# A change to a kernel

A Trainium2 kernel in raw Bass. Each change is traced through the code before it is run; then its result is given, and at the end why.

## The inputs

From the reference program:

~~~python
D_MODEL = 2048
BATCH = 1
SEQ = 1024
DEPTH = 1
CHUNK = 64
D_MIX = D_MODEL
RMS_EPS = 1e-6
RWKV_WIDTH = D_MIX // 2
RWKV_HEAD = 64
RWKV_HEADS = RWKV_WIDTH // RWKV_HEAD
DECAY_RANK = max(32, int(round(1.8 * RWKV_WIDTH ** 0.5 / 32)) * 32)
ICLR_RANK = max(32, int(round(1.8 * RWKV_WIDTH ** 0.5 / 32)) * 32)
GATE_RANK = max(32, int(round(0.6 * RWKV_WIDTH ** 0.8 / 32)) * 32)
RWKV_GN_EPS = 64e-5
RWKV_IN = 3 * RWKV_WIDTH + DECAY_RANK + ICLR_RANK + GATE_RANK
ATTN_WIDTH = D_MIX - RWKV_WIDTH
ATTN_HEAD_DIM = 64
ATTN_HEADS = ATTN_WIDTH // ATTN_HEAD_DIM
ATTN_KV_HEADS = max(1, ATTN_HEADS // 8)
WINDOW = 128
WINDOW_CHUNKS = WINDOW // CHUNK
ATTN_IN = ATTN_WIDTH + 2 * ATTN_KV_HEADS * ATTN_HEAD_DIM
IN_TOTAL = RWKV_IN + ATTN_IN
N_GROUPS = 4
EXPERTS_PER_GROUP = 8
N_EXPERTS = N_GROUPS * EXPERTS_PER_GROUP
TOP_K = 2
EXPERT_HIDDEN = D_MODEL // 4
MOE_BLOCK = 128
kernel_name = 'hybrid_rwkv7_swa_sink_hier_moe'
~~~

The reference program's inputs, by name, type and shape:

~~~text
x: float32 [1, 1024, 2048]
norm_mix_g: float32 [1, 2048]
w_in: float32 [1, 2048, 4640]
shift_mu: float32 [1, 3360]
w0: float32 [1, 1024]
w_lora_up: float32 [1, 64, 1024]
a0: float32 [1, 1024]
a_lora_up: float32 [1, 64, 1024]
g_lora_up: float32 [1, 160, 1024]
k_k: float32 [1, 1024]
k_a: float32 [1, 1024]
r_k: float32 [1, 16, 64]
ln_x_g: float32 [1, 1024]
ln_x_b: float32 [1, 1024]
attn_sinks: float32 [1, 16]
w_out: float32 [1, 2048, 2048]
norm_ffn_g: float32 [1, 2048]
router_group_w: float32 [1, 2048, 4]
router_group_b: float32 [1, 4]
router_expert_w: float32 [1, 4, 2048, 8]
router_expert_b: float32 [1, 4, 8]
expert_w_gate: float32 [1, 32, 2048, 512]
expert_w_up: float32 [1, 32, 2048, 512]
expert_w_down: float32 [1, 32, 512, 2048]
norm_final_g: float32 [2048]
~~~

## The kernel

This version passes the check below. Parts that the changes do not touch are left out, as marked.

~~~python
import math
from contextlib import ExitStack
import numpy as np
import concourse.bass as bass
from concourse import mybir
F32 = mybir.dt.float32
F32R = mybir.dt.float32r
I32 = mybir.dt.int32
U32 = mybir.dt.uint32
U8 = mybir.dt.uint8
ALU = mybir.AluOpType
ACT = mybir.ActivationFunctionType
AXX = mybir.AxisListType.X
P = 128
SEQ = 1024
D = 2048
TT = SEQ // P
KT = D // P
HALF = 512
NH = SEQ // HALF
RMS_EPS = 1e-6
HEAD = 64
RW = 1024
RANK_W, RANK_A, RANK_G = 64, 64, 160
RWKV_IN = 3 * RW + RANK_W + RANK_A + RANK_G
AW = 1024
KVW = 128
IN_TOTAL = RWKV_IN + AW + 2 * KVW
PAIRS = RW // P
# ... lines 30 to 42 left out
def project_in(nc, x, norm_g, w_in, zT, ident_d):
    xv = x.rearrange("(t p) d -> p t d", p=P)
    RAW = 3
    with ExitStack() as ctx:
        sb = lambda n, s, d=F32: ctx.enter_context(nc.sbuf_tensor(n, s, d))
        sem = semaphores(nc, ctx)
        hn_hi = sb("hn_hi", [P, KT, SEQ], F32R)
        hn_lo = sb("hn_lo", [P, KT, SEQ], F32R)
        ident = sb("ident_a", [P, P])
# ... lines 52 to 55 left out
        ps = [ctx.enter_context(nc.psum_tensor(f"psA{i}", [P, HALF], F32)) for i in range(8)]
# ... lines 57 to 63 left out
        with ExitStack() as ctx2:
            xt = ctx2.enter_context(nc.sbuf_tensor("xt", [P, TT, D], F32))
            junk = hn_lo[:, 0:D // HALF, HALF:]
            with nc.Block() as block:
# ... lines 68 to 82 left out
                def _(act):
                    def evacuate(h):
                        for k in range(KT):
                            n = h * KT + k
                            act.wait_ge(transposed, n + 1)
                            nc.scalar.activation(hn_hi[:, k, h * HALF:(h + 1) * HALF], ps[n % 4][:, :], ACT.Copy,
                                                 scale=g_col[:, k:k + 1]).then_inc(hi_ready, 1)
# ... lines 90 to 207 left out
LEVELS = 7
BASE = 4
BB = 1 << BASE
QW = 2 * BB
QB = P // QW
DROW = BB * (QW + 1)
# ... lines 214 to 217 left out
GIVEN = 10
KW = 192
Q0 = RWKV_IN
K0, V0 = Q0 + AW, Q0 + AW + KVW
# ... lines 222 to 224 left out
class Count:
    def __init__(self, sem, per_turn):
        self.sem, self.per_turn = sem, per_turn
    def at(self, turn, n):
        return turn * self.per_turn + n
def mix_heads(nc, zT, params, mu_lora, w_up, a_up, g_up, sinks_b, bias_tab, consts, diag, v_rows, yT):
    ident_d, ones_d, sel_d, score_mask_d, level_mask_d = consts
    a_diag, m_diag = diag
    with ExitStack() as ctx:
        sb = lambda n, s, d=F32: ctx.enter_context(nc.sbuf_tensor(n, s, d))
        sem = semaphores(nc, ctx)
        cnt = lambda n, k: Count(sem(n), k)
        ident, ones = sb("ident_b", [P, P]), sb("ones_b", [P, P])
        sel = sb("sel_b", [P, 2])
        score_mask = sb("score_mask", [P, 4 * P], U8)
        level_mask = sb("level_mask", [P, LEVELS - 1 - BASE, 2 * P], U8)
        par_all, par_full = sb("par_all", [P, PAIRS, GIVEN]), sb("par_full", [P, PAIRS, 14])
        par, lnx = sb("par", [P, 14]), sb("lnx", [P, 2])
        mul, oml = sb("mul", [P, 3]), sb("oml", [P, 3])
        z3 = sb("z3", [P, 3, SEQ + 1])
# ... lines 245 to 248 left out
        wa_act, g1_act, g2_act = sb("wa_act", [P, SEQ]), sb("g1_act", [P, SEQ]), sb("g2_act", [32, SEQ])
        wa_w = sb("wa_w", [P, P])
        g1_w, g2_w = sb("g1_w", [P, P]), sb("g2_w", [32, P])
        lw, ac, ER, Lc, La = (sb(n, [P, SEQ]) for n in ("lw", "ac", "ER", "Lc", "La"))
        sq, k2, gT, ynat = (sb(n, [P, SEQ]) for n in ("sq", "k2", "gT", "ynat"))
        bv_buf = sb("bv", [P, 2, SEQ])
        BT, KTt, rrk, rep = ac, k2, lw, sq
        rows_of = lambda turn, i: (k_buf, r_buf)[i][:, turn % 2, :]
# ... lines 257 to 263 stand in the diff
        AD, MT = sb("AD", [P, BB * BB + BB]), sb("MT", [P, BB * BB + BB])
        prod, WT = sb("prod", [P, BB * BB * 2]), sb("WT", [P, BB * BB // 4])
        m_half, m_sum, dec = sb("m_half", [P, TT]), sb("m_sum", [P, TT]), sb("dec", [P, TT])
        nrm, rn, mh = sb("nrm", [P, UNITS]), sb("rn", [P, UNITS]), sb("mh", [P, UNITS])
        RU, Un = sb("RU", [P, P]), sb("Un", [P, P])
        Ss, Sd = sb("Ss", [P, 2, P]), sb("Sd", [P, P])
        st, ag = sb("st", [P, UNITS, 6]), sb("ag", [P, UNITS, 2])
        var, rng_ = sb("var", [P, UNITS]), sb("rng_", [P, UNITS])
        ps = [ctx.enter_context(nc.psum_tensor(f"psB{i}", [P, HALF], F32)) for i in range(5)]
# ... lines 273 to 276 left out
        ps_U = ps[NAT_BANK][:, 3 * P:]
# ... lines 278 to 285 stand in the diff
        bias = sb("bias", [P, 2, KW])
        S, E = sb("S", [P, 2, 2, KW + 1]), sb("E", [P, 2, 2, KW + 1])
# ... lines 288 to 290 left out
        psC = ctx.enter_context(nc.psum_tensor("psC", [P, 3, HALF], F32))
# ... lines 292 to 304 stand in the diff
        sinks_set = sem("sinks_set")
        slot_filled, slot_read = cnt("slot_filled", TT + 4), cnt("slot_read", TT + 4)
        first_masked, sink_set = cnt("first_masked", 1), cnt("sink_set", 1)
        p_done, p_set, o_set, f_set = (cnt(n, TT) for n in ("p_done", "p_set", "o_set", "f_set"))
        o_stored, y_stored = sem("o_stored"), sem("y_stored")
        par_set, lnx_set = cnt("par_set", 1), cnt("lnx_set", 1)
        scaled, mixed = cnt("scaled_b", 3), cnt("mixed", 3)
        lora_done, tanhed = cnt("lora_done", 4), cnt("tanhed", 4)
        gate_done, gated = cnt("gate_done", 2), cnt("gated", 2)
# ... lines 314 to 320 left out
        nat_done, nat_set = cnt("nat_done", TT), cnt("nat_set", TT)
# ... lines 322 to 327 left out
        zero_stored = sem("zero_stored")
# ... lines 329 to 340 left out
        def odd_blocks(a, lev):
            return a.rearrange("p (m two b) -> p m two b", two=2, b=1 << lev)[:, :, 1, :]
        def odd_blocks_of(a, lev):
            return a.rearrange("p u (m two b) -> p u m two b", two=2, b=1 << lev)[:, :, :, 1, :]
        def packed(a, lev):
            return a.rearrange("p (u m b) -> p u m b", u=8, b=1 << lev)
        def wait(eng, c, turn, n):
            eng.wait_ge(c.sem, c.at(turn, n))
        hs = lambda h: slice(h * HEAD, (h + 1) * HEAD)
# ... lines 350 to 451 left out
                body(turn, first=turn == 0, last=turn == PAIRS - 1)
# ... lines 453 to 469 stand in the diff
                    sp.dma_start(wa_w[64:128, :], a_up[:, cols]).then_inc(wa_loaded.sem, 16)
                def load_g(turn):
                    cols = bass.ds(turn * P, P)
                    sp.dma_start(g1_w[:, :], g_up[0:P, cols]).then_inc(g_loaded.sem, 16)
                    sp.dma_start(g2_w[:, :], g_up[P:RANK_G, cols]).then_inc(g_loaded.sem, 16)
                def load_q(turn):
                    sp.dma_start(qT[:, :], zT[bass.ds(Q0 + turn * P, P), :]).then_inc(q_loaded.sem, 16)
                    for h in range(2):
                        sp.dma_start(kT[hs(h), HEAD:], zT[bass.ds(K0 + turn // GROUP_PAIRS * HEAD, HEAD), :]).then_inc(q_loaded.sem, 16)
                    sp.dma_start(bias[:, :, :].rearrange("p h k -> p (h k)"), bias_tab[:, bass.ds(turn * 2 * KW, 2 * KW)]).then_inc(q_loaded.sem, 16)
# ... lines 480 to 487 left out
                def take_blocks(turn):
                    wait(sp, a_set, turn, 4)
                    for b in range(QB):
                        at = slice(b * QW, (b + 1) * QW)
                        sp.dma_start(quarter(a_diag, b), SC[at, :, 0, at]).then_inc(diag_saved.sem, 16)
                    wait(sp, diag_saved, turn, 16 * QB)
                    sp.dma_start(AD[:, 0:BB * BB].rearrange("r (i c) -> r i c", c=BB), corners(a_diag)).then_inc(diag_out.sem, 16)
                def return_blocks(turn):
                    wait(sp, inv_step, turn, 18)
                    sp.dma_start(corners(m_diag), prod[:, 0:BB * BB].rearrange("r (i c) -> r i c", c=BB)).then_inc(inv_saved.sem, 16)
                    wait(sp, inv_saved, turn, 16)
                    sp.sem_inc(sp_seen, 1)
                    wait(sp, x_zeroed, turn, 1)
                    for b in range(QB):
                        at = slice(b * QW, (b + 1) * QW)
                        sp.dma_start(X[at, :, b % 2 * QW:(b % 2 + 1) * QW], quarter(m_diag, b)).then_inc(diag_back.sem, 16)
                def store_y(turn):
                    wait(sp, y_ready, turn, 2)
                    sp.dma_start(yT[bass.ds(turn * P, P), :], gT[:, :]).then_inc(y_stored, 16)
                def front_loads(turn):
                    wait(sp, lora_done, turn - 1, 4)
# ... lines 509 to 515 stand in the diff
                    if ahead:
                        front_loads(turn + 2)
                    if not last:
                        wait(sp, gate_done, turn, 2)
                        load_g(turn + 1)
                        take_blocks(turn + 1)
# ... lines 522 to 525 left out
                        wait(sp, slot_filled, turn, TT + 3)
                        sp.sem_inc(sp_seen, 1)
# ... lines 528 to 550 stand in the diff
                sp.wait_ge(o_stored, 16 * PAIRS)
                sp.wait_ge(y_stored, 16 * PAIRS)
            @block.gpsimd
            def _(pool):
                nc.gpsimd.memset(mh[:, :], -0.5).then_inc(mh_set, 1)
                pool.wait_ge(mh_set, 1)
                def norm(turn):
                    wait(pool, norm_set, turn, 1)
                    nc.gpsimd.tensor_tensor(rn[:, :], nrm[:, :], mh[:, :], ALU.pow).then_inc(norm_pow.sem, 1)
# ... lines 560 to 563 left out
                def body(turn, first=False, last=False):
                    if not first:
                        spread(turn - 1, TT - 1)
                    if not last:
                        norm(turn + 1)
                        wait(pool, y_done, turn, through(LEVELS - 1, PACKS))
                        pool.sem_inc(pool_seen, 1)
# ... lines 571 to 608 stand in the diff
                    if i == 0 and not first:
                        wait(act, bonus_done, turn - 1, 2)
                    o, b = ((lw, W0_H), (ac, A0_H))[i // 2]
                    nc.scalar.activation(o[:, half(i % 2)], ps[LORA_BANK[i]][:, :], ACT.Tanh, bias=par[:, b:b + 1], scale=0.5).then_inc(tanhed.sem, 1)
                def square(turn):
                    wait(act, mixed, turn, 1)
                    nc.scalar.activation(sq[:, :], shifted(turn, 1), ACT.Square, scale=par[:, K_K:K_K + 1]).then_inc(squared.sem, 1)
                def exps(turn):
# ... lines 617 to 621 left out
                    nc.scalar.activation(Lc[:, :], Lc[:, :], ACT.Exp, scale=-1.0).then_inc(exped.sem, 1)
# ... lines 623 to 627 left out
                def copy_nat(turn, j):
                    wait(act, nat_done, turn, j + 1)
                    nc.scalar.activation(nat[:, j, :, :].rearrange("p a c -> p (a c)"), ps[NAT_BANK][:, 0:3 * P], ACT.Copy).then_inc(nat_set.sem, 1)
# ... lines 631 to 639 left out
                def body(turn, first=False, last=False):
# ... lines 641 to 691 left out
                    for j in range(TT):
                        if j < TT - 1:
                            wait(act, s_set, turn, j + 1)
                            nc.scalar.activation(Sd[:, :], Ss[:, j % 2, :], ACT.Copy, scale=dec[:, j:j + 1]).then_inc(sd_set.sem, 1)
                        wait(act, rhs_done, turn, j + 1)
                        nc.scalar.activation(RU[:, :], ps_rhs, ACT.Copy).then_inc(rhs_set.sem, 1)
                        wait(act, u_done, turn, j + 1)
                        nc.scalar.activation(Un[:, :], ps_U, ACT.Copy).then_inc(u_set.sem, 1)
                        wait(act, out_done, turn, j + 1)
                        nc.scalar.activation(ynat[:, tile(j)], ps_out, ACT.Copy).then_inc(out_set.sem, 1)
                        if not last:
                            copy_nat(turn + 1, j)
                        if j >= LAG:
                            shift(turn, j - LAG)
# ... lines 706 to 723 stand in the diff
            def invert_blocks(dve, turn, part):
                DONE = (0, 7, 13, 15, 18)
                v, steps = nc.vector, [DONE[part]]
                def link(ins):
                    steps[0] += 1
                    ins.then_inc(inv_step.sem, 1)
                    wait(dve, inv_step, turn, steps[0])
                def at(m, size):
                    x = size * (BB + 1)
                    return m[:, 0:BB // size * x].rearrange("p (d x) -> p d x", x=x)
                def in_fours():
                    a, m = at(AD, SUB), at(MT, SUB)
                    n = BB // SUB
                    rows = m[:, :, 0:SUB * BB].rearrange("p d (j k) -> p d j k", k=BB)
                    link(v.tensor_copy(m[:, :, 1:2], a[:, :, BB:BB + 1]))
                    for i in range(2, SUB):
                        t = prod[:, 0:n * i * i].rearrange("p (d j k) -> p d j k", d=n, j=i)
                        link(v.tensor_tensor(t, a[:, :, i * BB:i * BB + i].unsqueeze(2).broadcast_to([P, n, i, i]), rows[:, :, 0:i, 0:i], ALU.mult))
                        link(v.tensor_reduce(rows[:, :, 0:i, i], t, AXX, ALU.add))
                M3 = MT[:, 0:BB * BB].rearrange("p (i j) -> p i j", j=BB)
                A3 = AD[:, 0:BB * BB].rearrange("p (i j) -> p i j", j=BB)
                def joined(size, d, halves):
                    lo_, hi_ = 2 * d * size, (2 * d + 1) * size
                    low, high = slice(lo_, lo_ + size), slice(hi_, hi_ + size)
                    t = prod[:, 0:size ** 3].rearrange("p (i j k) -> p i j k", i=size, j=size)
                    w = WT[:, 0:size * size].rearrange("p (j i) -> p j i", i=size)
                    wide = lambda x, ax: x.unsqueeze(ax).broadcast_to([P, size, size, size])
                    if 0 in halves:
                        link(v.tensor_tensor(t, wide(A3[:, high, low], 2), wide(M3[:, low, low], 1), ALU.mult))
                        link(v.tensor_reduce(w.rearrange("p j i -> p i j"), t, AXX, ALU.add))
                    if 1 in halves:
                        link(v.tensor_tensor(t, wide(M3[:, high, high].rearrange("p k i -> p i k"), 2), wide(w, 1), ALU.mult))
                        link(v.tensor_reduce(M3[:, low, high].rearrange("p j i -> p i j"), t, AXX, ALU.add))
                if part == 0:
                    wait(dve, diag_out, turn, 16)
                    in_fours()
                    joined(SUB, 0, (0,))
                elif part == 1:
                    joined(SUB, 0, (1,))
                    joined(SUB, 1, (0, 1))
                elif part == 2:
                    joined(2 * SUB, 0, (0,))
                else:
                    joined(2 * SUB, 0, (1,))
                    link(v.tensor_copy(prod[:, 0:BB * BB].rearrange("p (j i) -> p i j", i=BB), M3))
                assert steps[0] == DONE[part + 1], steps[0]
            @block.vector
# ... lines 771 to 814 stand in the diff
                    ins.then_inc(dve_step.sem, 1)
                    wait(dve, dve_step, turn, steps[0])
                here = lambda turn, a, b: par_full[:, bass.ds(turn, 1), a:b].rearrange("p a c -> p (a c)")
# ... lines 818 to 820 left out
                def shift_in(turn, i, k):
                    wait(dve, scaled, turn, k + 1)
                    o = shifted(turn, i)
                    nc.vector.scalar_tensor_tensor(o, z3[:, i, 0:SEQ], par[:, i:i + 1], o, ALU.mult, ALU.add).then_inc(mixed.sem, 1)
# ... lines 825 to 832 left out
                def spread_norms(turn):
                    wait(dve, norm_pow, turn, 1)
                    nc.vector.tensor_copy(rep[:, :].rearrange("p (u c) -> p u c", c=HEAD),
                                          rn[:, :].unsqueeze(2).broadcast_to([P, UNITS, HEAD])).then_inc(norm_rep.sem, 1)
# ... lines 837 to 842 left out
                def log_decay(turn, first=False):
                    steps[0] = 0
                    wait(dve, tanhed, turn, 2)
                    link(turn, nc.vector.tensor_scalar(lw[:, :], lw[:, :], C0, C0, ALU.mult, ALU.add))
                    for j in range(TT):
                        ins = nc.vector.tensor_tensor_scan(Lc[:, tile(j)], lw[:, tile(j)], lw[:, tile(j)], 0.0, ALU.add, ALU.bypass)
                    link(turn, ins)
                    Lv = Lc[:, :].rearrange("p (j c) -> p j c", c=P)
                    link(turn, nc.vector.tensor_scalar(m_half[:, :], Lv[:, :, P - 1:P].rearrange("p j c -> p (j c)"), 0.5, None, ALU.mult))
                    if not first:
                        wait(dve, dec_set, turn - 1, 1)
                    nc.vector.tensor_tensor(m_sum[:, 0:TT - 1], m_half[:, 0:TT - 1], m_half[:, 1:TT], ALU.add).then_inc(cum_set.sem, 1)
                def centre(turn):
                    Lv = Lc[:, :].rearrange("p (j c) -> p j c", c=P)
# ... lines 857 to 875 stand in the diff
                def mask_scores(turn, u):
                    wait(dve, scored, turn, u + 1)
                    dve.sem_inc(seen, 1)
                    nc.vector.copy_predicated(SC[:, u, 1:, :].rearrange("p a c -> p (a c)"), score_mask[:, P:], ps[SCORE_BANK[u % 2]][:, P:]).then_inc(score_set.sem, 1)
                def mask_a(turn, r):
                    for h in range(2):
                        wait(dve, a_scored, turn, 2 * r + h + 1)
                        dve.sem_inc(seen, 1)
                        nc.vector.copy_predicated(SC[:, 8 * r + h:8 * r + 8:2, 0, :], score_mask[:, 0:P].unsqueeze(1).broadcast_to([P, 4, P]),
                                                  ps[SCORE_BANK[h]][:, :].rearrange("p (a c) -> p a c", c=P)).then_inc(a_set.sem, 1)
                def bonus(turn, i):
                    wait(dve, bonus_done, turn, i + 1)
                    wait(dve, mixed, turn, 3)
                    nc.vector.tensor_tensor(bv_buf[:, turn % 2, half(i)], ps[BONUS_BANK[i]][:, :], mix[:, 1, half(i)], ALU.mult).then_inc(bonus_set.sem, 1)
# ... lines 890 to 918 left out
                def body(turn, first=False, last=False):
# ... lines 920 to 943 left out
                    for lev in range(BASE, LEVELS):
                        for g in range(PACKS):
# ... lines 946 to 950 left out
                            nc.vector.copy_predicated(T1[:, lev - BASE, g, :], level_mask[:, lev - BASE, :], ps[T_BANK[g]][:, 0:2 * P]).then_inc(t_set.sem, 1)
                        attend(attend_dve, dve, turn, f"level {lev}")
                        if lev == BASE:
                            if not first:
                                finish_half(turn - 1, 1)
                            nc.vector.tensor_copy(lnx[:, :], here(turn, LNX_G, LNX_G + 2)).then_inc(lnx_set.sem, 1)
# ... lines 957 to 966 stand in the diff
                            wait(dve, s_done, turn, j + 1)
                            wait(dve, sd_set, turn, j + 1)
                            for h in range(2):
                                ins = nc.vector.scalar_tensor_tensor(Ss[hs(h), (j + 1) % 2, hs(h)], ps_S[hs(h), hs(h)], dec[hs(h), j:j + 1],
                                                                     Sd[hs(h), hs(h)], ALU.mult, ALU.add)
# ... lines 972 to 986 left out
                        if not last:
                            if j == 0:
                                mask_a(n, 1)
                            elif j == 1:
                                mask_scores(n, 2)
                                mask_scores(n, 3)
                            elif 3 <= j <= 6:
                                invert_blocks(dve, n, j - 3)
                        if turn + 2 < PAIRS:
                            if j == TT - 3:
                                parameters(turn + 2)
# ... lines 998 to 1021 stand in the diff
                normalise(PAIRS - 1, TT - 1)
                finish_half(PAIRS - 1, 0)
# ... lines 1024 to 1039 stand in the diff
                        wait(pe, wa_loaded, turn, 32)
                        if turn >= 2:
# ... lines 1042 to 1044 left out
                    if i >= 2:
                        wait(pe, tanhed, turn, i - 1)
                    rows = slice(i // 2 * HEAD, (i // 2 + 1) * HEAD)
                    mm(ps[LORA_BANK[i]][:, :], wa_w[rows, :], wa_act[rows, half(i % 2)], start=True, stop=True).then_inc(lora_done.sem, 1)
                def sums(turn):
                    wait(pe, squared, turn, 1)
                    if turn:
                        wait(pe, bonus_set, turn - 1, 1)
                    for j in range(TT):
                        ins = mm(ps[SUM_BANK][:, 2 * j:2 * j + 2], sq[:, tile(j)], sel[:, :], start=True, stop=True)
                    ins.then_inc(summed.sem, 1)
                def widen(turn):
                    wait(pe, norm_rep, turn, 1)
                    for i in range(2):
                        wait(pe, tanhed, turn, 4)
# ... lines 1060 to 1178 left out
                def body(turn, first=False, last=False):
# ... lines 1180 to 1223 left out
                    wait(pe, y_set, turn, through(LEVELS - 1, PACKS))
                    for j in range(TT):
# ... lines 1226 to 1228 left out
                        if not last:
# ... lines 1230 to 1235 left out
                            elif j:
                                scores(n, j)
                        attend(attend_pe, pe, turn, f"chunk {j}")
                        if not last:
                            if j == 0:
# ... lines 1241 to 1258 stand in the diff
NG, EPG = 4, 8
NE = NG * EPG
# ... lines 1261 to 1263 left out
MAX_OVER = SEQ * TOPK // P - 1
# ... lines 1265 to 1267 left out
KQ = 4
CHUNKS = KT // KQ
def project_out(nc, yT, w_out, x, h_all):
# ... lines 1271 to 1274 left out
    with ExitStack() as ctx:
        sb = lambda n, s, d=F32: ctx.enter_context(nc.sbuf_tensor(n, s, d))
        sem = semaphores(nc, ctx)
        y_raw = sb("y_raw", [P, 2, KQ, HALF])
        y_hi, y_lo = sb("y_hi", [P, KT, HALF], F32R), sb("y_lo", [P, KT, HALF], F32R)
        raw = sb("wo_raw", [P, 2, KQ, HALF])
        hi, lo = sb("wo_hi", [P, 2, KQ, HALF], F32R), sb("wo_lo", [P, 2, KQ, HALF], F32R)
        ps = [ctx.enter_context(nc.psum_tensor(f"psD{i}", [P, HALF], F32)) for i in range(8)]
# ... lines 1283 to 1386 left out
def route(nc, h_all, norm_g, router_w, router_b, consts, xn, table, info, ahead):
    ident_d, idx_d, before_d = consts
    with ExitStack() as ctx:
        sb = lambda n, s, d=F32: ctx.enter_context(nc.sbuf_tensor(n, s, d))
        sem = semaphores(nc, ctx)
        ident, before, ones = sb("ident_r", [P, P]), sb("before", [P, P]), sb("ones_r", [P, P])
# ... lines 1393 to 1611 left out
RAWS, SPLITS = 6, 3
# ... lines 1613 to 1623 left out
def experts(nc, xn, table, w_gate, w_up, w_down, ident_d, yk, raw, w_loaded):
# ... lines 1625 to 1627 left out
    with ExitStack() as ctx:
        sb = lambda n, s, d=F32: ctx.enter_context(nc.sbuf_tensor(n, s, d))
        sem = semaphores(nc, ctx)
        ident = sb("ident_e", [P, P])
# ... lines 1632 to 1642 left out
        const_loaded, slots_loaded, cleared = sem("const_loaded_e"), sem("slots_loaded"), sem("cleared")
# ... lines 1644 to 1878 left out
def experts_over(nc, xn, table, info, w_gate, w_up, w_down, ident_d, yk):
# ... lines 1880 to 1882 left out
    with ExitStack() as ctx:
        sb = lambda n, s, d=F32: ctx.enter_context(nc.sbuf_tensor(n, s, d))
        sem = semaphores(nc, ctx)
        ident = sb("ident_o", [P, P])
# ... lines 1887 to 2005 left out
def finish(nc, h_all, yk, norm_g, out):
    yv = yk.rearrange("(t p c) d -> p t c d", p=P, c=TOPK)
    ov = out.rearrange("(t p) d -> p t d", p=P)
    with ExitStack() as ctx:
        sb = lambda n, s, d=F32: ctx.enter_context(nc.sbuf_tensor(n, s, d))
        sem = semaphores(nc, ctx)
# ... lines 2012 to 2019 left out
        with nc.Block() as block:
# ... lines 2021 to 2050 left out
            def _(dve):
                v = nc.vector
                def scale(t):
# ... lines 2054 to 2068 left out
def mask_tables():
    r, c = np.arange(P)[:, None], np.arange(P)[None, :]
    ident = np.eye(P, dtype=np.float32)
    same_head = (r // HEAD == c // HEAD).astype(np.float32)
    head_of = np.stack([(np.arange(P) // HEAD == h) for h in range(2)], 1).astype(np.float32)
    before, upto = r < c, r <= c
    score_mask = np.concatenate([c < r, upto, before, upto], 1).astype(np.float32)
    rq, cq = r % HEAD, c[:, :HEAD]
    levels = [(i, ((rq >> i) % 2 == 0) & (cq >> i == (rq >> i) + 1)) for i in range(BASE, LEVELS - 1)]
    level_mask = np.concatenate([np.tile(m[:, (cq[0] >> i) % 2 == 1], (1, 8)) for i, m in levels], 1).astype(np.float32)
# ... lines 2079 to 2088 left out
    return dict(ident=ident, same_head=same_head, head_of=head_of, score_mask=score_mask, level_mask=level_mask,
                bias=bias, cols=np.tile(cols, (P, 1)), before=before.astype(np.float32))
def lay_out(inputs):
# ... lines 2092 to 2098 left out
    mu_lora = np.zeros((P, 3), np.float32)
    for i in range(3):
        part = mu[3 * RW + i * P:min(3 * RW + (i + 1) * P, RWKV_IN)]
# ... lines 2102 to 2110 left out
        mu_lora=mu_lora,
        w_lora_up=one("w_lora_up"), a_lora_up=one("a_lora_up"), g_lora_up=one("g_lora_up"),
        sinks=across(one("attn_sinks")),
# ... lines 2114 to 2121 left out
def build(nc, t, out):
    scratch = lambda n, s, d=F32: nc.dram_tensor(n, s, d, kind="Internal").ap()
    zT, yT = scratch("zT", (IN_TOTAL, SEQ)), scratch("yT", (D, SEQ))
# ... lines 2125 to 2134 left out
        sem = semaphores(nc, weights)
        w_loaded = [sem(f"w_loaded_e{i}") for i in range(RAWS)]
        raw = weights.enter_context(nc.sbuf_tensor("raw", [P, RAWS, 4 * HALF], F32))
# ... lines 2138 to 2153 left out
~~~

## The check

Each version is built for the chip and then run in the instruction-level simulator with its race detector on. The run must end, and the outputs must be finite and agree with the reference within bounds. A version can fail by a data race, a semaphore race, a deadlock, NaN or inf, wrong values, a read of memory that it has not written, or a refusal by the build. The simulator fills memory that was never written with NaN and refuses most reads of bytes that still belong to an earlier tile. The race detector takes semaphore waits and drains, with what follows from them, as order. Queue order serves between TensorE's matmuls and transposes, except in the row-tile case below; on another engine it does not order a compute instruction's write after an earlier compute instruction's read, whatever the distance. It also counts as data races, when nothing orders them, two engines on one PSUM bank and 32-partition quadrant, reads included; two matmuls from different row tiles of one tiling mode into one bank and quadrant; and two Pool instructions in which different Q7 cores both read or both write the same 16 partitions, the cores being counted from each operand's start partition. A wait on an engine's compute instruction covers its earlier compute instructions. Most reads of SBUF or PSUM bytes last written under another tensor's name are refused, padding included.

## Change 1, to the kernel above

~~~diff
--- before.py
+++ after.py
@@ -257,7 +257,10 @@
         X, Y = sb("X", [P, UNITS, HEAD]), sb("Y", [P, UNITS, P])
         nat = sb("nat", [P, TT, 3, P])
         SC = sb("SC", [P, UNITS, 4, P])
-        masks_wide = SC[...].rearrange("p u a c -> p (u a c)")[:, 0:4 * P + (LEVELS - 1 - BASE) * 2 * P]
+        masks_wide = X[...].rearrange("p u c -> p (u c)")
+        flat_nat = nat[...].rearrange("p j a c -> p (j a c)")
+        raw_wa, raw_g1, vT = (flat_nat[:, i * SEQ:(i + 1) * SEQ] for i in range(3))
+        raw_g2 = ynat[0:32, :]
         T1, T6 = sb("T1", [P, LEVELS - 1 - BASE, 2, 2 * P]), sb("T6", [HEAD, 2, 4 * P])
         low, high = slice(0, HEAD), slice(HEAD, P)
         TOP = LEVELS - 1
@@ -278,8 +281,7 @@
         ps_flip = ps[NAT_BANK][:, 3 * P:]
         LAG = 3
         kT = sb("kT", [P, HEAD + SEQ])
-        vT = sq
-        v_all = nat[:, :, 0, :]
+        v_all = gT[:, :].rearrange("p (j c) -> p j c", c=P)
         v_now, v_prev = sb("v_now", [P, TT, HEAD]), sb("v_prev", [HEAD, TT, HEAD])
         sinks = sb("sinks", [P, 2 * PAIRS])
         qT, oT = sb("qT", [P, SEQ]), sb("oT", [P, SEQ])
@@ -292,13 +294,16 @@
         ps_s = psC[:, 0:2, 0:KW]
         ps_o, ps_f = psC[:, 0, 2 * P:3 * P], psC[:, 1, 2 * P:3 * P]
         ps_main, ps_prev = psC[:, 2, 0:2 * P], psC[0:HEAD, 2, 2 * P:]
-        const_loaded = sem("const_loaded")
-        zl_loaded = sem("zl_loaded")
+        par_loaded, mul_loaded, ident_loaded, mask_loaded, sinks_loaded = (
+            sem(n) for n in ("par_loaded", "mul_loaded", "ident_loaded", "mask_loaded", "sinks_loaded"))
+        raw_loaded = [sem(f"raw_loaded{i}") for i in range(3)]
+        y_zeroed, sc_zeroed = sem("y_zeroed"), sem("sc_zeroed")
         masks_set, zeros_set, full_set = sem("masks_set"), sem("zeros_set"), sem("full_set")
         lora_a, lora_v = sem("lora_a"), sem("lora_v")
         seen, pool_seen, sp_seen = sem("seen_b"), sem("pool_seen_b"), sem("sp_seen_b")
         setup_done = sem("setup_done")
-        z_loaded, wa_loaded, g_loaded, q_loaded = cnt("z_loaded", 48), cnt("wa_loaded", 32), cnt("g_loaded", 32), cnt("q_loaded", 64)
+        z_loaded = [cnt(f"z_loaded{i}", 16) for i in range(3)]
+        wa_loaded, g_loaded, q_loaded = cnt("wa_loaded", 32), cnt("g_loaded", 32), cnt("q_loaded", 64)
         v_loaded, pads_set, v_done, v_set, v_stored = sem("v_loaded"), sem("pads_set"), sem("v_done"), sem("v_set"), sem("v_stored")
         v_fetched = cnt("v_fetched", 32)
         biased, least_set, softened, rden_set = (cnt(n, TT) for n in ("biased", "least_set", "softened", "rden_set"))
@@ -453,17 +458,8 @@
         with nc.Block() as block:
             @block.sync
             def _(sp):
-                for o, i in ((ident[...], ident_d), (ones[...], ones_d), (sel[...], sel_d), (par_all[...], params), (mul[...], mu_lora),
-                             (masks_wide[:, 0:4 * P], score_mask_d), (masks_wide[:, 4 * P:], level_mask_d)):
-                    sp.dma_start(o, i).then_inc(const_loaded, 16)
-                sp.dma_start(z3[:, 0, 1:], zT[3 * RW:3 * RW + P, :]).then_inc(zl_loaded, 16)
-                sp.dma_start(z3[:, 1, 1:], zT[3 * RW + P:3 * RW + 2 * P, :]).then_inc(zl_loaded, 16)
-                sp.dma_start(z3[0:32, 2, 1:], zT[3 * RW + 2 * P:RWKV_IN, :]).then_inc(zl_loaded, 16)
-                sp.dma_start(vT[:, :], zT[V0:V0 + KVW, :]).then_inc(v_loaded, 16)
-                sp.dma_start(sinks[:, :], sinks_b).then_inc(v_loaded, 16)
-                def load_z(turn):
-                    for i in (1, 0, 2):
-                        sp.dma_start(z3[:, i, 1:], zT[bass.ds(turn * P + i * RW, P), :]).then_inc(z_loaded.sem, 16)
+                def load_z(turn, i):
+                    sp.dma_start(z3[:, i, 1:], zT[bass.ds(turn * P + i * RW, P), :]).then_inc(z_loaded[i].sem, 16)
                 def load_wa(turn):
                     cols = bass.ds(turn * P, P)
                     sp.dma_start(wa_w[0:64, :], w_up[:, cols]).then_inc(wa_loaded.sem, 16)
@@ -509,7 +505,8 @@
                     load_wa(turn)
                     wait(sp, scaled, turn - 1, 3)
                     wait(sp, mixed, turn - 1, 3)
-                    load_z(turn)
+                    for i in (1, 0, 2):
+                        load_z(turn, i)
                 def body(turn, first=False, ahead=True, last=False):
                     if not first:
                         store_y(turn - 1)
@@ -528,23 +525,34 @@
                         load_v(turn + 1)
                     wait(sp, f_set, turn, TT)
                     sp.dma_start(yT[bass.ds(RW + turn * P, P), :], oT[:, :]).then_inc(o_stored, 16)
+                sp.dma_start(par_all[...], params).then_inc(par_loaded, 16)
+                load_z(0, 1)
+                sp.dma_start(raw_wa, zT[3 * RW:3 * RW + P, :]).then_inc(raw_loaded[0], 16)
+                sp.dma_start(mul[...], mu_lora).then_inc(mul_loaded, 16)
                 load_wa(0)
+                load_z(0, 0)
+                for o, i in ((sel[...], sel_d), (ident[...], ident_d), (ones[...], ones_d)):
+                    sp.dma_start(o, i).then_inc(ident_loaded, 16)
+                load_z(0, 2)
+                sp.dma_start(masks_wide[:, 0:4 * P], score_mask_d).then_inc(mask_loaded, 16)
+                sp.dma_start(masks_wide[:, 4 * P:], level_mask_d).then_inc(mask_loaded, 16)
+                sp.dma_start(vT, zT[V0:V0 + KVW, :]).then_inc(v_loaded, 16)
+                sp.dma_start(raw_g1, zT[3 * RW + P:3 * RW + 2 * P, :]).then_inc(raw_loaded[1], 16)
+                sp.dma_start(raw_g2, zT[3 * RW + 2 * P:RWKV_IN, :]).then_inc(raw_loaded[2], 16)
+                sp.dma_start(sinks[:, :], sinks_b).then_inc(sinks_loaded, 16)
+                sp.wait_ge(y_zeroed, 1)
+                sp.dma_start(m_diag, Y[:, 0:5, :].rearrange("p u c -> p (u c)")[:, 0:DROW]).then_inc(zero_stored, 16)
                 load_g(0)
                 load_q(0)
-                sp.wait_ge(lora_v, 8)
-                sp.wait_ge(lora_a, 6)
-                load_z(0)
-                sp.wait_ge(zeros_set, 8)
-                sp.dma_start(m_diag, Y[:, 0:5, :].rearrange("p u c -> p (u c)")[:, 0:DROW]).then_inc(zero_stored, 16)
+                front_loads(1)
+                take_blocks(0)
                 sp.wait_ge(v_set, TT)
                 sp.dma_start(v_rows.rearrange("(j p) c -> p j c", p=P), v_all).then_inc(v_stored, 16)
+                sp.wait_ge(zero_stored, 16)
+                return_blocks(0)
                 sp.wait_ge(v_stored, 16)
                 sp.wait_ge(pads_set, 2)
                 load_v(0)
-                front_loads(1)
-                take_blocks(0)
-                sp.wait_ge(zero_stored, 16)
-                return_blocks(0)
                 for turn in range(PAIRS):
                     body(turn, first=turn == 0, ahead=turn < PAIRS - 2, last=turn == PAIRS - 1)
                 store_y(PAIRS - 1)
@@ -571,38 +579,37 @@
                         nc.gpsimd.memset(X[:, :, :].rearrange("p u c -> p (u c)"), 0.0).then_inc(x_zeroed.sem, 1)
                     for j in range(TT - 1):
                         spread(turn, j)
+                nc.gpsimd.memset(Y[:, :, :].rearrange("p u c -> p (u c)"), 0.0).then_inc(y_zeroed, 1)
+                nc.gpsimd.memset(SC[...].rearrange("p u a c -> p (u a c)"), 0.0).then_inc(sc_zeroed, 1)
+                norm(0)
+                pool.wait_ge(masks_set, 2)
                 nc.gpsimd.memset(X[:, :, :].rearrange("p u c -> p (u c)"), 0.0).then_inc(x_zeroed.sem, 1)
-                norm(0)
                 run(body)
                 spread(PAIRS - 1, TT - 1)
             @block.scalar
             def _(act):
-                act.wait_ge(const_loaded, 16 * 7)
-                act.wait_ge(zl_loaded, 48)
-                act.wait_ge(lora_v, 1)
-                for i, (o, n) in enumerate(((wa_act, P), (g1_act, P), (g2_act, 32))):
-                    nc.scalar.activation(o[:, :], z3[0:n, i, 1:], ACT.Copy, scale=oml[0:n, i:i + 1]).then_inc(lora_a, 1)
-                act.wait_ge(lora_v, 4)
-                nc.scalar.activation(wa_act[0:64, :], wa_act[0:64, :], ACT.Tanh).then_inc(lora_a, 1)
-                nc.scalar.activation(g1_act[:, :], g1_act[:, :], ACT.Tanh, scale=0.5).then_inc(lora_a, 1)
-                nc.scalar.activation(g2_act[:, :], g2_act[:, :], ACT.Tanh, scale=0.5).then_inc(lora_a, 1)
-                for j in range(TT):
-                    act.wait_ge(v_done, j + 1)
-                    nc.scalar.activation(v_all[:, j, :], ps[2 + j % 2][:, 0:P], ACT.Copy).then_inc(v_set, 1)
-                act.wait_ge(lora_a, 6)
-                act.wait_ge(v_set, TT)
+                def scale_raw(i, o, raw, n):
+                    act.wait_ge(raw_loaded[i], 16)
+                    act.wait_ge(lora_v, 1)
+                    nc.scalar.activation(o[:, :], raw, ACT.Copy, scale=oml[0:n, i:i + 1]).then_inc(lora_a, 1)
+                def value_rows():
+                    for j in range(TT):
+                        act.wait_ge(v_done, j + 1)
+                        nc.scalar.activation(v_all[:, j, :], ps[j % 2][:, 0:P], ACT.Copy).then_inc(v_set, 1)
                 def scale_k(turn):
-                    wait(act, z_loaded, turn, 48)
+                    wait(act, z_loaded[1], turn, 16)
                     wait(act, par_set, turn, 1)
                     nc.scalar.activation(shifted(turn, 1), z3[:, 1, 1:], ACT.Copy, scale=par[:, OMU_K:OMU_K + 1]).then_inc(scaled.sem, 1)
                 def scale_r(turn):
                     if turn >= 2:
                         wait(act, ar_used, turn - 2, TT)
+                    wait(act, z_loaded[0], turn, 16)
                     nc.scalar.activation(shifted(turn, 0), z3[:, 0, 1:], ACT.Copy, scale=par[:, OMU_R:OMU_R + 1]).then_inc(scaled.sem, 1)
                 def scale_v(turn, first=False):
                     if not first:
                         wait(act, nat_done, turn - 1, TT)
                         wait(act, bonus_set, turn - 1, 2)
+                    wait(act, z_loaded[2], turn, 16)
                     nc.scalar.activation(shifted(turn, 2), z3[:, 2, 1:], ACT.Copy, scale=par[:, OMU_V:OMU_V + 1]).then_inc(scaled.sem, 1)
                 def tanh(turn, i, first=False):
                     wait(act, lora_done, turn, i + 1)
@@ -706,18 +713,28 @@
                         attend(attend_act, act, turn, f"chunk {j}")
                         if j == TT - 2 and turn + 2 < PAIRS:
                             scale_k(turn + 2)
-                act.wait_ge(v_stored, 16)
                 scale_k(0)
+                scale_raw(0, wa_act, raw_wa, P)
                 square(0)
                 scale_r(0)
+                act.wait_ge(lora_v, 2)
+                nc.scalar.activation(wa_act[0:64, :], wa_act[0:64, :], ACT.Tanh).then_inc(lora_a, 1)
+                scale_v(0, first=True)
                 tanh(0, 0, first=True)
                 tanh(0, 1)
                 tanh(0, 2)
                 tanh(0, 3)
-                scale_v(0, first=True)
+                scale_raw(1, g1_act, raw_g1, P)
+                scale_raw(2, g2_act, raw_g2, 32)
                 exps(0)
+                value_rows()
                 for j in range(TT):
                     copy_nat(0, j)
+                    if j == 3:
+                        act.wait_ge(lora_v, 4)
+                        nc.scalar.activation(g1_act[:, :], g1_act[:, :], ACT.Tanh, scale=0.5).then_inc(lora_a, 1)
+                        nc.scalar.activation(g2_act[:, :], g2_act[:, :], ACT.Tanh, scale=0.5).then_inc(lora_a, 1)
+                act.wait_ge(v_stored, 16)
                 run(body)
                 for j in range(TT - LAG, TT):
                     shift(PAIRS - 1, j)
@@ -771,44 +788,35 @@
             def _(dve):
                 nc.vector.memset(kT[:, 0:HEAD], 0.0).then_inc(pads_set, 1)
                 nc.vector.memset(v_prev[:, 0, :], 0.0).then_inc(pads_set, 1)
-                nc.vector.memset(Y[:, :, :].rearrange("p u c -> p (u c)"), 0.0).then_inc(zeros_set, 1)
                 for i in range(3):
                     nc.vector.memset(z3[:, i, 0:1], 0.0).then_inc(zeros_set, 1)
-                dve.wait_ge(const_loaded, 16 * 7)
-                nc.vector.tensor_copy(score_mask[:, :], masks_wide[:, 0:4 * P]).then_inc(masks_set, 1)
-                nc.vector.tensor_copy(level_mask[...].rearrange("p l c -> p (l c)"), masks_wide[:, 4 * P:]).then_inc(masks_set, 1)
-                dve.wait_ge(masks_set, 2)
-                nc.vector.memset(SC[...].rearrange("p u a c -> p (u a c)"), 0.0).then_inc(zeros_set, 1)
                 nc.vector.memset(AD[:, :], 0.0).then_inc(zeros_set, 1)
                 nc.vector.memset(MT[:, :], 0.0).then_inc(zeros_set, 1)
+                nc.vector.memset(Ss[:, :, :].rearrange("p b c -> p (b c)"), 0.0).then_inc(zeros_set, 1)
+                nc.vector.memset(m_half[:, :], 0.0).then_inc(zeros_set, 1)
                 dve.wait_ge(zeros_set, 7)
                 nc.vector.memset(MT[:, :].rearrange("p (i c) -> p i c", c=BB + 1)[:, :, 0:1], 1.0).then_inc(zeros_set, 1)
-                for b in range(2):
-                    for lev in range(BASE, TOP):
-                        for q in range(2):
-                            nc.vector.tensor_copy(packed(T1[hs(q), lev - BASE, b, :], lev),
-                                                  odd_blocks(ident[hs(q), hs(q)], lev).unsqueeze(1).broadcast_to([HEAD, 8, HEAD >> lev + 1, 1 << lev]))\
-                                .then_inc(zeros_set, 1)
-                dve.wait_ge(zeros_set, 8 + (TOP - BASE) * 4)
-                nc.vector.tensor_scalar(oml[:, :], mul[:, 0:3], -1.0, 1.0, ALU.mult, ALU.add).then_inc(lora_v, 1)
-                dve.wait_ge(zl_loaded, 48)
-                for i, (o, n) in enumerate(((wa_act, P), (g1_act, P), (g2_act, 32))):
-                    dve.wait_ge(lora_a, i + 1)
-                    nc.vector.scalar_tensor_tensor(o[:, :], z3[0:n, i, 0:SEQ], mul[0:n, i:i + 1], o[:, :], ALU.mult, ALU.add).then_inc(lora_v, 1)
-                for i, (o, n) in enumerate(((g1_act, P), (g2_act, 32))):
-                    dve.wait_ge(lora_a, 5 + i)
-                    nc.vector.tensor_scalar(o[:, :], o[:, :], 0.5, 0.5, ALU.mult, ALU.add).then_inc(lora_v, 1)
-                dve.wait_ge(lora_a, 6)
-                nc.vector.memset(Ss[:, :, :].rearrange("p b c -> p (b c)"), 0.0).then_inc(lora_v, 1)
-                nc.vector.memset(m_half[:, :], 0.0).then_inc(lora_v, 1)
+                dve.wait_ge(par_loaded, 16)
                 for o, n, i, a, b in ((0, 3, 0, 1.0, 0.0), (OMU_R, 3, 0, -1.0, 1.0), (W0_H, 2, 3, 0.5, 0.0), (K_K, 1, 5, 1.0, 0.0),
                                       (KA_H, 1, 6, 0.5, 0.0), (ONE_M_KA, 1, 6, -0.5, 1.0), (R_K, 3, 7, 1.0, 0.0)):
                     nc.vector.tensor_scalar(par_full[:, :, o:o + n], par_all[:, :, i:i + n], a, b, ALU.mult, ALU.add).then_inc(full_set, 1)
                 dve.wait_ge(full_set, 7)
-                dve.wait_ge(lora_v, 8)
-                dve.wait_ge(v_loaded, 32)
-                nc.vector.tensor_scalar(sinks[:, :], sinks[:, :], -1.0, None, ALU.mult).then_inc(sinks_set, 1)
-                dve.wait_ge(sinks_set, 1)
+                def shift_raw(i, o, raw, n, at):
+                    dve.wait_ge(lora_a, at)
+                    nc.vector.scalar_tensor_tensor(o[:, 1:], raw[:, 0:SEQ - 1], mul[0:n, i:i + 1], o[:, 1:], ALU.mult, ALU.add).then_inc(lora_v, 1)
+                def set_masks():
+                    dve.wait_ge(mask_loaded, 32)
+                    nc.vector.tensor_copy(score_mask[:, :], masks_wide[:, 0:4 * P]).then_inc(masks_set, 1)
+                    nc.vector.tensor_copy(level_mask[...].rearrange("p l c -> p (l c)"), masks_wide[:, 4 * P:]).then_inc(masks_set, 1)
+                def set_doubling():
+                    for b in range(2):
+                        for lev in range(BASE, TOP):
+                            for q in range(2):
+                                nc.vector.tensor_copy(packed(T1[hs(q), lev - BASE, b, :], lev),
+                                                      odd_blocks(ident[hs(q), hs(q)], lev).unsqueeze(1).broadcast_to([HEAD, 8, HEAD >> lev + 1, 1 << lev]))\
+                                    .then_inc(zeros_set, 1)
+                    dve.wait_ge(sinks_loaded, 16)
+                    nc.vector.tensor_scalar(sinks[:, :], sinks[:, :], -1.0, None, ALU.mult).then_inc(sinks_set, 1)
                 steps = [0]
                 def link(turn, ins):
                     steps[0] += 1
@@ -857,19 +865,22 @@
                     nc.vector.tensor_tensor(Lv, Lv, m_half[:, :].unsqueeze(2).broadcast_to([P, TT, P]), ALU.subtract).then_inc(cum_set.sem, 1)
                     wait(dve, cum_set, turn, 2)
                     nc.vector.tensor_tensor(La[:, :], Lc[:, :], lw[:, :], ALU.subtract).then_inc(cum_set.sem, 1)
+                def key_rate(turn):
                     wait(dve, tanhed, turn, 4)
                     link(turn, nc.vector.tensor_scalar(k2[:, :], ac[:, :], par[:, KA_H:KA_H + 1], par[:, ONE_M_KA:ONE_M_KA + 1], ALU.mult, ALU.add))
                     link(turn, nc.vector.tensor_tensor(k2[:, :], shifted(turn, 1), k2[:, :], ALU.mult))
-                def bonus_rates(turn):
+                def bonus_rate(turn):
                     wait(dve, cum_set, turn, 3)
                     wait(dve, mixed, turn, 2)
                     nc.vector.scalar_tensor_tensor(rrk[:, :], shifted(turn, 0), par[:, R_K:R_K + 1], k2[:, :], ALU.mult, ALU.mult).then_inc(bonus_in.sem, 1)
+                def keys_rate(turn):
                     wait(dve, kk_set, turn, 2)
                     link(turn, nc.vector.scalar_tensor_tensor(ac[:, :], ac[:, :], 1.0, keys_of(turn), ALU.add, ALU.mult))
-                def operands(turn):
+                def operands_a(turn):
                     wait(dve, exped, turn, 3)
                     nc.vector.scalar_tensor_tensor(BT[:, :], ac[:, :], 0.5, Lc[:, :], ALU.mult, ALU.mult).then_inc(ops_set.sem, 1)
                     nc.vector.scalar_tensor_tensor(keys_of(turn), keys_of(turn), -1.0, La[:, :], ALU.mult, ALU.mult).then_inc(ops_set.sem, 1)
+                def operands_b(turn):
                     nc.vector.tensor_tensor(KTt[:, :], k2[:, :], Lc[:, :], ALU.mult).then_inc(ops_set.sem, 1)
                     nc.vector.tensor_tensor(shifted(turn, 0), shifted(turn, 0), ER[:, :], ALU.mult).then_inc(ops_set.sem, 1)
                     assert steps[0] == dve_step.per_turn, steps[0]
@@ -957,10 +968,18 @@
                         if not last:
                             if lev == BASE:
                                 unit_keys(n)
-                            (log_decay, centre, bonus_rates)[lev - BASE](n)
+                            if lev == BASE:
+                                log_decay(n)
+                            elif lev == BASE + 1:
+                                centre(n)
+                                key_rate(n)
+                            else:
+                                bonus_rate(n)
+                                keys_rate(n)
                     nc.vector.memset(Ss[:, 0, :], 0.0).then_inc(s_set.sem, 1)
                     if not last:
-                        operands(n)
+                        operands_a(n)
+                        operands_b(n)
                     wait(dve, dec_set, turn, 1)
                     for j in range(TT):
                         if j < TT - 1:
@@ -998,24 +1017,47 @@
                             elif j == TT - 1:
                                 shift_in(turn + 2, 1, 0)
                 parameters(0)
+                dve.wait_ge(mul_loaded, 16)
+                nc.vector.tensor_scalar(oml[:, :], mul[:, 0:3], -1.0, 1.0, ALU.mult, ALU.add).then_inc(lora_v, 1)
                 shift_in(0, 1, 0)
                 keys(0)
+                shift_raw(0, wa_act, raw_wa, P, 1)
                 shift_in(0, 0, 1)
                 norms(0)
+                shift_in(0, 2, 2)
+                set_masks()
+                log_decay(0, first=True)
                 spread_norms(0)
-                shift_in(0, 2, 2)
+                centre(0)
                 unit_keys(0)
-                log_decay(0, first=True)
-                centre(0)
-                bonus_rates(0)
-                operands(0)
+                wait(dve, tanhed, 0, 4)
+                keys_rate(0)
+                operands_a(0)
+                dve.wait_ge(masks_set, 2)
+                dve.wait_ge(sc_zeroed, 1)
                 mask_a(0, 0)
                 mask_a(0, 1)
+                key_rate(0)
+                bonus_rate(0)
+                operands_b(0)
+                for part in range(4):
+                    invert_blocks(dve, 0, part)
                 for j in range(TT):
                     mask_scores(0, 2 * j)
                     mask_scores(0, 2 * j + 1)
-                for part in range(4):
-                    invert_blocks(dve, 0, part)
+                    if j == 0:
+                        dve.wait_ge(ident_loaded, 48)
+                        set_doubling()
+                    if j == 1:
+                        shift_raw(1, g1_act, raw_g1, P, 3)
+                        shift_raw(2, g2_act, raw_g2, 32, 4)
+                    if j == 5:
+                        for i, o in enumerate((g1_act, g2_act)):
+                            dve.wait_ge(lora_a, 5 + i)
+                            nc.vector.tensor_scalar(o[:, :], o[:, :], 0.5, 0.5, ALU.mult, ALU.add).then_inc(lora_v, 1)
+                dve.wait_ge(zeros_set, 8 + (TOP - BASE) * 4)
+                dve.wait_ge(sinks_set, 1)
+                dve.wait_ge(lora_v, 6)
                 run(body)
                 normalise(PAIRS - 1, TT - 2)
                 stats(PAIRS - 1, TT - 1)
@@ -1024,16 +1066,7 @@
                 finish_half(PAIRS - 1, 1)
             @block.tensor
             def _(pe):
-                pe.wait_ge(const_loaded, 16 * 7)
-                pe.wait_ge(lora_a, 6)
-                pe.wait_ge(lora_v, 8)
-                pe.wait_ge(v_loaded, 32)
-                pe.wait_ge(pads_set, 2)
-                for j in range(TT):
-                    if j >= 2:
-                        pe.wait_ge(v_set, j - 1)
-                    nc.tensor.transpose(ps[2 + j % 2][:, 0:P], vT[:, tile(j)], ident[:, :]).then_inc(v_done, 1)
-                pe.wait_ge(v_set, TT)
+                pe.wait_ge(ident_loaded, 48)
                 mm = nc.tensor.matmul
                 def lora(turn, i):
                     if i == 0:
@@ -1241,18 +1274,27 @@
                                 scores_a(n, 1)
                             elif j == 1:
                                 scores(n, 1)
+                sums(0)
+                pe.wait_ge(lora_a, 2)
                 for i in range(4):
                     lora(0, i)
-                sums(0)
                 widen(0)
                 wait(pe, kk_set, 0, 2)
                 scores_a(0, 0)
                 scores_a(0, 1)
+                pe.wait_ge(v_loaded, 16)
+                for j in range(TT):
+                    if j >= 2:
+                        pe.wait_ge(v_set, j - 1)
+                    nc.tensor.transpose(ps[j % 2][:, 0:P], vT[:, tile(j)], ident[:, :]).then_inc(v_done, 1)
+                pe.wait_ge(v_set, TT)
                 for j in range(TT):
                     if j:
                         wait(pe, nat_set, 0, j)
                     flip_nat(0, j)
                     scores(0, j)
+                pe.wait_ge(lora_v, 6)
+                pe.wait_ge(pads_set, 2)
                 run(body)
                 for j in range(TT - LAG, TT):
                     flip_out(PAIRS - 1, j)
~~~

### Trace

1. Hunks in order.
- masks_wide moves from SC to X. raw_wa, raw_g1 and vT become thirds of nat; raw_g2 is ynat[0:32].
- vT leaves sq, and v_all moves from nat to gT.
- const_loaded and zl_loaded are split into several semaphores; z_loaded becomes three counters of 16 per turn.
- SP: constant loads are reordered, front_loads(1) and take_blocks(0) come earlier, and the v store falls between take_blocks and return_blocks.
- Pool: now zeroes Y and SC, then X after masks_set.
- ACT: scale_raw and value_rows are interleaved with the turn-0 prologue; the g tanhs sit at j == 3.
- DVE: set-up becomes shift_raw, set_masks and set_doubling; centre, bonus_rates and operands are split and reordered.
- PE: value transposes use ps[j % 2] after scores_a, and waits are spread.

2. Sizes. UNITS is 16, since T1 is packed with 8 units per pack and mask_scores covers 2*TT units, so X is 16*64 = 1024 columns. masks_wide needs 512 + 2*256 = 1024, which fits exactly. nat has 8*3*128 = 3072 columns: raw_wa 0:1024, raw_g1 1024:2048, vT 2048:3072. gT as 8 x 128 fits. Allocations do not grow.

3. Counts. zeros_set gets 3 + AD + MT + Ss + m_half = 7, then 8, then 2*2*2 = 8 more, making 16. The last wait is 8 + 2*4 = 16. lora_v: oml 1, shift_raw(0) 2, the g shifts 3 and 4, the last two 6. lora_a: 1, tanh 2, g scales 3 and 4, g tanhs 5 and 6. ident_loaded is 48 and mask_loaded is 32; both waits take full totals, so a partial DMA count cannot satisfy them.

4. Does X lose the masks before they are read? Pool runs `pool.wait_ge(masks_set, 2)` before the X memset, and return_blocks(0) waits x_zeroed. SC is zeroed before `dve.wait_ge(sc_zeroed, 1)`. Y goes to m_diag after y_zeroed. These are ordered.

5. Can the prologue deadlock? sums(0) needs square(0), which needs mixed 1, which needs scale_k(0). scale_raw(0) needs lora_v 1, issued before keys(0). shift_raw(0) needs lora_a 1. The first tanh needs lora_a 2, which needs lora_v 2, and PE then runs lora. log_decay(0) takes tanhed 2. spread_norms needs norm_pow, and Pool's norm(0) precedes its mask wait. No printed cycle appears. DVE runs mask_a after only operands_a, so ops_set is 2 then. The wait in scores_a is left out; its operands BT and keys are the two already set.

6. Order of the rate functions. In the body it is key_rate, bonus_rate, keys_rate. In the prologue it is keys_rate(0), operands_a(0), the mask_a calls, then key_rate(0). keys_rate writes `ac[:, :]` as (ac + 1)*keys. operands_a then writes BT, which is ac (`BT, KTt, rrk, rep = ac, k2, lw, sq`). key_rate then computes `k2` from `ac[:, :]*KA_H + ONE_M_KA`. It therefore takes BT instead of the tanh of the rate. k2 of turn 0 is finite and wrong, feeding KTt and the bonus. This is a value fault on every schedule, seen at the comparison.

7. nat while raw inputs live there. copy_nat(0, j) writes columns 384j to 384j+384: j=0 0:384, j=1 384:768, j=2 768:1152, j=3 1152:1536, j=4 1536:1920, j=7 2688:3072. For raw_wa, ACT waited lora_v 2 before its first tanh, so shift_raw(0) has finished. For vT, PE waits v_set TT before any flip_nat. Both are closed.

8. raw_g1, columns 1024:2048. ACT's own scale_raw(1) read comes before PE's first value transpose completion is consumed; its DVE reader is another matter. DVE runs `shift_raw(1, g1_act, raw_g1, P, 3)` at j == 1, after mask_scores(0, 2) and mask_scores(0, 3), reading `raw[:, 0:SEQ - 1]`, flat columns 1024:2047. Is copy_nat(0, 2), which writes 1024:1152, held behind that read?

9. copy_nat is printed whole: `wait(act, nat_done, turn, j + 1)`, so it needs nat_done 3 from flip_nat(0, 2). ACT's `act.wait_ge(lora_v, 4)` comes inside `if j == 3`, after copy_nat(0, 2) and copy_nat(0, 3) were issued. ACT earlier waited only lora_v 2. No ACT wait covers shift_raw(1).

10. Could PE carry the order? PE's sequence is flip_nat(0,0), scores(0,0), nat_set 1, flip_nat(0,1), scores(0,1), nat_set 2, flip_nat(0,2). The waits inside flip_nat and scores are left out. What could they cover? DVE reaches shift_raw(1) after score_set 4, and its following score_set is from mask_scores(0, 4). That waits scored 5, produced by scores(0, 2), which PE issues after flip_nat(0, 2). A wait on score_set 5 ahead of flip_nat(0, 2) would close a cycle. Waits on score_set up to 4 cover only instructions before shift_raw(1). The only increments at or after the read available in time are lora_v 3 and 4, and PE's printed lora_v wait comes after the whole loop. SP and Pool offer no lora_v wait either.

11. The same holds at j=3: mask_scores(0, 4) may already be possible after scores(0, 2), but ACT still waits only nat_done 4, so columns 1152:1536 are doubtful too. From j=4, ACT has passed lora_v 4. Thus copy_nat(0, 2) on ACT and shift_raw(1) on DVE touch nat columns 1024:1152 with nothing ordering them. The Trainium skill's overview states that the engines are independent processors synchronised only by semaphores, so program position gives no order here.

12. Remaining places. raw_g2 in ynat is read before lora_v 4, which ACT awaits before the body writes ynat. gT is protected from ACT by v_stored. front_loads(1) waits scaled 3 and mixed 3, covering z3 readers. SP waits v_set TT before storing v_all. Whether ps[0] and ps[1] meet a score bank cannot be settled, as the bank indices are left out.

13. Weighing. Two faults stand: the unordered write and read on nat in the turn-0 prologue, and the turn-0 k2 built from an overwritten ac. The race is met during execution, before outputs can be compared, and no unseen PE wait on score_set could mend it. A race report is expected first; wrong values would follow if it were passed over. A stall stays possible only if scores_a demands more than ops_set 2.

Verdict before the run: it fails with a data race (chance of passing: 2 in 100).

### Result

The version failed with a data race.

~~~text
RaceCondition: Single-core race (core 0)
WRITE(nat) without proper synchronization with prior op READ(nat) which is DVE instruction #172, but this WRITE is only synchronized with DVE instructions through #160.
Prior Instruction I-3649 : DVE TensorScalarPtr wait:S[lora_a]>=3 out=[dt.float32@g1_act_set+1:[[1024, 128], [1, 1023]]] in=[dt.float32@nat_set+1024:[[3072, 128], [1, 1023]], dt.float32@mul_set+1:[[3, 128], [1, 1]], dt.float32@g1_act_set+1:[[1024, 128], [1, 1023]]] op0=AluOpType.mult reverse0=False op1=AluOpType.add reverse1=False apply_transpose=False is_tensor_scalar_addr=False is_scalar_tensor_tensor=True is_tensor_tensor_scan=False negate_second_output=False  update:S[lora_v]++1
Current Instruction I-1698 : ACT Activation wait:S[nat_done]>=3 out=[dt.float32@nat_set+768:[[3072, 128], [1, 384]]] in=[dt.float32@psB2_set:[[512, 128], [1, 384]], 0, 1, 0] func=ActivationFunctionType.Copy  update:S[nat_set]++1
~~~

## Trying a fix

Steps 8 to 11: DVE #172, shift_raw(1), reads nat+1024 for 1023 columns; ACT writes nat+768 for 384, synchronized only through #160. The wait for lora_v 4 must precede copy_nat(0, 2). Step 6's ac slip is mended too, and bonus_rate(0)'s k2 read is fenced before operands_b(0).

~~~diff
--- before.py
+++ after.py
@@ -730,7 +730,8 @@
                 value_rows()
                 for j in range(TT):
+                    if j == 2:
+                        act.wait_ge(lora_v, 4)
                     copy_nat(0, j)
                     if j == 3:
-                        act.wait_ge(lora_v, 4)
                         nc.scalar.activation(g1_act[:, :], g1_act[:, :], ACT.Tanh, scale=0.5).then_inc(lora_a, 1)
                         nc.scalar.activation(g2_act[:, :], g2_act[:, :], ACT.Tanh, scale=0.5).then_inc(lora_a, 1)
@@ -1031,5 +1032,5 @@
                 centre(0)
                 unit_keys(0)
-                wait(dve, tanhed, 0, 4)
+                key_rate(0)
                 keys_rate(0)
                 operands_a(0)
@@ -1038,6 +1039,6 @@
                 mask_a(0, 0)
                 mask_a(0, 1)
-                key_rate(0)
                 bonus_rate(0)
+                wait(dve, bonus_in, 0, 1)
                 operands_b(0)
                 for part in range(4):
~~~

lora_v 4 completes both raw shifts before ACT writes nat column 1024. DVE reaches them after scores(0, 1), which PE issues before it needs nat_set 2, so no cycle shows. key_rate(0) now reads the intact ac, with the same link count. The bonus_in wait counts an increment already issued. Left-out bank waits and a late reader of gT could still hide a fault, but a pass is more likely. Chance of passing: 82 in 100.

The patched version passed the check.

The pass confirms in the simulator (the patched version was not run on a chip) that waiting for `lora_v` 4 before `copy_nat(0, 2)` cures the race. "must precede" is too strong: count 3 already covers `raw_g1`; 4 adds `shift_raw(2)`. Copies 2 and 3 lose their overlap with these shifts, and `key_rate(0)` its later place. Neither its move nor the `bonus_in` wait was tested alone. The forecast's bank and `gT` doubts rest on left-out lines.

## Why change 1 failed

The write has to be ordered after the earlier read. The Trainium skill's architecture overview gives the basis: engines run in parallel and synchronize only through semaphores. The kernel before the change had no such overlay: the gate rows were read from `z3`. A chip can be harmed, since the copy can overwrite gate inputs before they are read; that is not run.

The trace in hindsight. The forecast of a race was right, and steps 8 to 10 decided it. Step 10 reasoned around the left-out waits of `flip_nat` and `scores`; the message confirms that nothing carried the order as far as the read. Step 6's `k2` fault never showed in a result, since the race ended the run before the comparison, but it follows from the in-place write of `ac` in `keys_rate` and from `BT, KTt, rrk, rep = ac, k2, lw, sq`, and the patched version removes it. In the prologue of change 1 `operands_b(0)` overwrites `k2` (as `KTt`) and `shifted(0, 0)` after `bonus_rate(0)` has read them, on the same engine and with no wait between. Before the change, the linked write of `ac` stood between them, and its wait covered that read; the `bonus_in` wait of the patch restores the order. The pass settles, for the simulator, the value-transpose banks left open in step 12 and the stall doubted in step 13, as those lines are kept.

To carry over. When set-up inputs are parked in a buffer that a later loop fills piece by piece, compute which trip first overlaps each parked range and find the wait on its last reader before that trip; when a fused helper is split and reordered, check in-place writes such as that of `ac` in `keys_rate`, and aliases such as `BT = ac`, between the pieces, and check that each write still has a wait between it and the earlier reads of its bytes.
